# A change to a kernel

A Trainium2 kernel in raw Bass. Each change is traced through the code before it is run; then its result is given, and at the end why.

## The inputs

From the reference program:

~~~python
D_MODEL = 1024
BATCH = 1
SEQ = 512
DEPTH = 1
D_MIX = D_MODEL
D_POOL = D_MIX // 2
POOL_WINDOWS = (2, 4, 8, 16)
N_POOL_GROUPS = len(POOL_WINDOWS)
POOL_GROUP = D_POOL // N_POOL_GROUPS
D_SSM = D_MIX - D_POOL
SSM_GROUP = 16
N_SSM_GROUPS = D_SSM // SSM_GROUP
SSM_STATE = 64
N_DIR = 2
DT_MIN = 0.001
DT_MAX = 0.1
N_EXPERT_GROUPS = 4
EXPERTS_PER_GROUP = 8
TOP_K_IN_GROUP = 2
D_EXPERT = D_MODEL // 4
D_PLE = 256
RMS_EPS = 1e-6
kernel_name = 'hymba_pool_s5_hmoe_block'
F32 = jnp.float32
~~~

The reference program's inputs, by name, type and shape:

~~~text
x: float32 [1, 512, 1024]
p: float32 [1, 1, 512, 256]
g_mix: float32 [1, 1024]
w_in: float32 [1, 1024, 1024]
pool_w: float32 [1, 4, 128, 128]
pool_scale: float32 [1, 512]
ssm_a_re: float32 [1, 2, 32, 64]
ssm_a_im: float32 [1, 2, 32, 64]
ssm_log_dt: float32 [1, 2, 32]
ssm_b_re: float32 [1, 2, 32, 64, 16]
ssm_b_im: float32 [1, 2, 32, 64, 16]
ssm_c_re: float32 [1, 2, 32, 16, 64]
ssm_c_im: float32 [1, 2, 32, 16, 64]
ssm_d: float32 [1, 512]
glu_w: float32 [1, 512, 512]
glu_b: float32 [1, 512]
w_out: float32 [1, 1024, 1024]
g_ffn: float32 [1, 1024]
router_grp_w: float32 [1, 1024, 4]
router_grp_b: float32 [1, 4]
router_exp_w: float32 [1, 4, 1024, 8]
router_exp_b: float32 [1, 4, 8]
exp_w_gate: float32 [1, 4, 8, 1024, 256]
exp_w_up: float32 [1, 4, 8, 1024, 256]
exp_w_down: float32 [1, 4, 8, 256, 1024]
g_ple: float32 [1, 1024]
ple_gate_w: float32 [1, 1024, 1024]
ple_gate_b: float32 [1, 1024]
ple_proj_w: float32 [1, 256, 1024]
g_final: float32 [1024]
~~~

## The kernel

This version passes the check below. Parts that the changes do not touch are left out, as marked.

~~~python
from contextlib import ExitStack
import concourse.bass as bass
import numpy as np
from concourse import mybir
ALU = mybir.AluOpType
ACT = mybir.ActivationFunctionType
AX = mybir.AxisListType
F32 = mybir.dt.float32
I32 = mybir.dt.int32
P = 128
T = 512
DM = 1024
# ... lines 13 to 27 left out
NE = NG * NEG
# ... lines 29 to 31 left out
CAP = 64
# ... lines 33 to 35 left out
LOADS = 8
# ... lines 37 to 45 left out
def constants():
# ... lines 47 to 61 left out
    place = np.broadcast_to((np.arange(P) % CAP).astype(np.float32), (P, P))
    return np.ascontiguousarray(np.concatenate([ident, tri, ones, edge, number, lower, pair, half, place], 1),
# ... lines 64 to 72 left out
def least(eng, sem, value):
    if isinstance(value, int) and value <= 0:
        return
    eng.wait_ge(sem, value)
class Chain:
    def __init__(self, eng, sem):
        self.eng, self.sem, self.n = eng, sem, 0
# ... lines 80 to 83 left out
    def settle(self):
        self.eng.wait_ge(self.sem, self.n)
def build(nc, A, out):
    ctx = ExitStack()
    with ctx:
# ... lines 89 to 150 left out
        Q = {"oh": M_XG, "X1": M_XT + DM, "X30": M_XT + DM, "X31": M_XT + DM + NT * P}
        q = 2 * DM
        for name, n in (("pr", NT * 32), ("pa", 2 * NT * 32), ("px", NT * 32), ("gm", NT), ("d4", NT * 4), ("e4", NT * 4), ("gs", NT), ("gp", NT),
                        ("g1", NT * 4), ("g2", NT), ("goh", NT * 4), ("sel", NT * 8),
                        ("m1", NT), ("q1", NT * 8), ("q2", NT), ("oh1", NT * 8), ("s2", NT * 8), ("m2", NT),
                        ("q3", NT * 8), ("q4", NT), ("oh2", NT * 8), ("df", NT), ("ex", NT), ("dn", NT),
                        ("M1", NT * 32), ("M2", NT * 32), ("MS", NT * 32), ("rk", 2 * NT), ("rk30", NT), ("rk31", NT), ("wt", 2 * NT),
                        ("rh", 2 * NT * 32), ("pm", 2 * NT),
                        ("wb", 2 * NT), ("pb", 2 * NT * 32), ("r1", NT), ("r2", NT), ("e1", NT), ("e2", NT), ("mx", 1)):
            Q[name] = q
            q += n
        assert q <= 4096
        z_d = scratch("z_d", [P, G * NCH])
        k_d = scratch("k_d", [G * CH, 15 * CH])
        v_d = scratch("v_d", [T, DM])
        tbl_d = scratch("tbl_d", [T * NE, 1], I32)
        pairs_d = scratch("pairs_d", [4 * T, DM // 2])
        ld_c, ld_small, ld_vec, ld_win0, ld_win1, ld_b, ld_craw, ld_poolw = (
            sem(n) for n in ("ld_c", "ld_small", "ld_vec", "ld_win0", "ld_win1", "ld_b", "ld_craw", "ld_poolw"))
        ld_x = [sem(f"ld_x{t}") for t in range(NT)]
        ld_wout0, ld_wlow, ld_wout1, ld_glu, ld_ppw, ld_wple, ld_fin = (
            sem(n) for n in ("ld_wout0", "ld_wlow", "ld_wout1", "ld_glu", "ld_ppw", "ld_wple", "ld_fin"))
        gu_ready = [sem(f"gu_ready{k}") for k in range(LOADS)]
        down_ready = [sem(f"down_ready{k}") for k in range(LOADS)]
        h_back = sem("h_back")
        half_in, x1_done = sem("half_in"), sem("x1_done")
        cmb_ps = sem("cmb_ps")
        dve_step, pool_step = sem("dve_step"), sem("pool_step")
        ss_done, rms_root, rstd_done, turned_ps, ut_done = (
            sem(n) for n in ("ss_done", "rms_root", "rstd_done", "turned_ps", "ut_done"))
        xn_done, ld_winb = sem("xn_done"), sem("ld_winb")
        c_ps, c_done, early, ld_dt, lam_red, lam_sin, lam_done, lam_ps = (
            sem(n) for n in ("c_ps", "c_done", "early", "ld_dt", "lam_red", "lam_sin",
                             "lam_done", "lam_ps"))
        ld_gain, kb_done = sem("ld_gain"), sem("kb_done")
        pow_done, pin_done = sem("pow_done"), sem("pin_done")
        win_ps, zs_done, zs_stored = sem("win_ps"), sem("zs_done"), sem("zs_stored")
        u_ready = [sem(f"u_ready{m}") for m in range(NB)]
        w_built, wt_ps, wt_done, e_ps, e_done = (
            sem(n) for n in ("w_built", "wt_ps", "wt_done", "e_ps", "e_done"))
        cw_built, k_ps, k_done, k_stored, toep_ready, tu_done = (
            sem(n) for n in ("cw_built", "k_ps", "k_done", "k_stored", "toep_ready", "tu_done"))
        zp_ps, zp_done, diff_done, a_ps, a_done, wo0_ps, wo0_sb, wo0_done = (
            sem(n) for n in ("zp_ps", "zp_done", "diff_done", "a_ps", "a_done", "wo0_ps", "wo0_sb", "wo0_done"))
        scan_a, scan_b, xo_fwd, xo_bwd, y_ps, y_even, y_odd, yt_ps = (
            sem(n) for n in ("scan_a", "scan_b", "xo_fwd", "xo_bwd", "y_ps", "y_even", "y_odd", "yt_ps"))
        yd_done, zg_done, glu_ps, gate_done, cat_done, wo1_ps, h_done = (
            sem(n) for n in ("yd_done", "zg_done", "glu_ps", "gate_done", "cat_done", "wo1_ps", "h_done"))
        v_done, log_ps, logit_sb = sem("v_done"), sem("log_ps"), sem("logit_sb")
        v_stored = [sem("v_stored_lo"), sem("v_stored_hi")]
        pick_lo = sem("pick_lo")
        d4_done, ex_done, mask_done, rank_ps, place_done, tbl_ps, slot_done, tbl_filled, tbl_set, idx_done = (
            sem(n) for n in ("d4_done", "ex_done", "mask_done", "rank_ps", "place_done", "tbl_ps", "slot_done",
                             "tbl_filled", "tbl_set", "idx_done"))
        ppt_ps, ppt_sb, pp_ps, pp_done = sem("ppt_ps"), sem("ppt_sb"), sem("pp_ps"), sem("pp_done")
        xg_ready = [sem(f"xg_ready{k}") for k in range(XBUF)]
        ys_stored = [sem(f"ys_stored{k}") for k in range(YBUF)]
        xT_ps, xT_sb, gu_ps, sg_sb, hg_sb, hT_ps, hT_sb, dn_ps, dn_sb = (
            sem(n) for n in ("xT_ps", "xT_sb", "gu_ps", "sg_sb", "hg_sb", "hT_ps", "hT_sb", "dn_ps", "dn_sb"))
        o_w, o_tbl, o_idx, o_xg, o_st, o_turn = (sem("o_" + n) for n in ("w", "tbl", "idx", "xg", "st", "turn"))
        moe_done, eps_set = sem("moe_done"), sem("eps_set")
        ld_pairs = [sem(f"ld_pairs{t}") for t in range(NT)]
        comb, ld_wple1, gate_ps, gate_in, gate_sb, gated, fin_done = (
            sem(n) for n in ("comb", "ld_wple1", "gate_ps", "gate_in", "gate_sb", "gated", "fin_done"))
        stored, half_root = sem("stored"), sem("half_root")
        ident = at(cst, ALL, C_ID, [[1, P]])
        ident32 = at(cst, (0, 32), C_ID, [[1, 32]])
        B_PIN, B_TMP, B_WT = 2, 3, 4
        E_BANK = (6, 6, 6, 4)
        PS_A2, PS_T1, PS_T2 = 0, 4 * G, 6 * G
        K_BANK = (2, 1, 6, 7, 4, 5)
        Y_BANK, A_BANK, P_BANK = (0, 1, 2, 4), (5, 6, 7), (2, 4, 2, 4)
        YT_BANK, G_BANK = (3, 0, 5, 1), (2, 4, 7, 6)
        XO_CUT = (0, 12, 24, 36, 48, 58, NCH)
        ZP_ORDER, M_ORDER = (3, 2, 1, 0), (0, 2, 1, 3)
        def y_split(b):
            return (at(ring, ALL, R_Y + b // 2 * 2 * T + b % 2 * 4 * CH, [[CH, 4], [P, L], [1, CH]]),
                    at(bank[Y_BANK[b]], ALL, 0, [[P, 4], [CH, L], [1, CH]]))
        PP_BANK = (0, 6)
        P_ROWS, P_PROJ = 19, (21, 23, 25, 27)
# ... lines 231 to 244 stand in the diff
        E_PPW, E_PIN, E_PPT = 10 * PIECE, 11 * PIECE, 11 * PIECE + NT * DPLE
        NA = NT - 1
        E_WPLE = (8 * PIECE, 0)
        O_SLOT, O_Y = 3 * PIECE, (NE - 3) % YBUF
        E_S = E_PIN
        M_GF, M_BP = 4096, 5120
        def stores(e):
            return 16 * (e // YBUF + 2 * (e % YBUF == 2))
        x_d = A["x"].rearrange("b s d -> (b s) d")
        wg_d = A["exp_w_gate"].rearrange("l g e d f -> (l g e) d f")
        wu_d = A["exp_w_up"].rearrange("l g e d f -> (l g e) d f")
        wd_d = A["exp_w_down"].rearrange("l g e f d -> (l g e) f d")
        out_d = out.rearrange("b s d -> (b s) d")
        block = ctx.enter_context(nc.Block())
        def vcol(c):
            return at(vec, ALL, c, [[1, 1]])
        def lam(k):
            return at(ring, (0, G), R_LAM + k * P, [[1, P]])
        def most(eng):
            return eng.value_load(at(flag, (0, 1), 0, [[1, 1]]), min_val=0, max_val=T)
        def load_piece(eng, e, k, to, done):
            w = (wg_d, wu_d, wd_d)[k]
# ... lines 267 to 279 stand in the diff
                sp.dma_start(at(h, ALL, t * DM, [[1, DM]]), x_d[t * P:(t + 1) * P, :]).then_inc(ld_x[t], 16)
                if t == 1:
                    sp.dma_start(cst[:, :], A["consts"]).then_inc(ld_c, 16)
            for j, done in ((0, ld_win0), (KC // 2, ld_winb)):
                sp.dma_start(at(big, ALL, j * DP, [[DP, KC // 2], [1, DP]]),
                             dr(A["w_in"], DP + j * P * DM, [[DM, P], [P * DM, KC // 2], [1, DP]])).then_inc(done, 16)
            for n, name in enumerate(("ssm_b_re", "ssm_b_im")):
                for d in range(2):
                    sp.dma_start(at(ring, (d * NS, d * NS + NS), R_BRAW + n * G * CH, [[CH, G], [1, CH]]),
                                 dr(A[name], d * G * NS * CH, [[CH, NS], [NS * CH, G], [1, CH]])
                                 ).then_inc(ld_b, 16)
            for n, name in enumerate(("ssm_c_re", "ssm_c_im")):
                for d in range(2):
                    sp.dma_start(at(ring, ALL, R_CRAW + n * 4 * P + d * NS, [[P, NB], [1, NS]]),
                                 dr(A[name], d * G * CH * NS, [[NS, P], [GB * CH * NS, NB], [1, NS]])
                                 ).then_inc(ld_craw, 16)
            for n, name in enumerate(("pool_scale", "ssm_d", "glu_b")):
                sp.dma_start(at(vrow, (4 * n, 4 * n + 4), 0, [[1, P]]),
                             dr(A[name], 0, [[P, 4], [1, P]])).then_inc(ld_vec, 16)
            sp.dma_start(at(vec, ALL, V_FFN, [[1, KC]]), dr(A["g_ffn"], 0, [[KC, P], [1, KC]])).then_inc(ld_vec, 16)
            sp.dma_start(at(vrow, (12, 20), 0, [[1, P]]), dr(A["g_ple"], 0, [[P, KC], [1, P]])).then_inc(ld_vec, 16)
            sp.dma_start(at(vrow, (20, 28), 0, [[1, P]]), dr(A["g_ffn"], 0, [[P, KC], [1, P]])).then_inc(ld_vec, 16)
            sp.dma_start(at(big, ALL, KC * DP, [[DP, KC], [1, DP]]),
                         dr(A["w_in"], 0, [[DM, P], [P * DM, KC], [1, DP]])).then_inc(ld_win1, 16)
            sp.wait_ge(turned_ps, KC)
            sp.dma_start(at(moe, ALL, M_PW, [[P, 4], [1, P]]),
                         dr(A["pool_w"], 0, [[P, P], [P * P, 4], [1, P]])).then_inc(ld_poolw, 16)
            sp.dma_start(at(rw, ALL, 0, [[NG + NE, KC], [1, NG]]),
                         dr(A["router_grp_w"], 0, [[NG, P], [P * NG, KC], [1, NG]])).then_inc(ld_poolw, 16)
            for g in range(NG):
                sp.dma_start(at(rw, ALL, NG + g * NEG, [[NG + NE, KC], [1, NEG]]),
                             dr(A["router_exp_w"], g * DM * NEG, [[NEG, P], [P * NEG, KC], [1, NEG]])
                             ).then_inc(ld_poolw, 16)
            sp.dma_start(at(rbias, ALL, 0, [[1, NG]]), dr(A["router_grp_b"], 0, [[0, P], [1, NG]])
                         ).then_inc(ld_poolw, 16)
            sp.dma_start(at(rbias, ALL, NG, [[1, NE]]), dr(A["router_exp_b"], 0, [[0, P], [1, NE]])
                         ).then_inc(ld_poolw, 16)
            for m in range(NB):
                sp.wait_ge(zs_done, m + 1)
                for g in range(GB):
                    sp.dma_start(dr(z_d, (m * GB + g) * NCH, [[G * NCH, CH], [CH * G * NCH, L], [1, NCH]]),
                                 at(zbuf, (CH * g, CH * g + CH), Z_SSM + m * T, [[NCH, L], [1, NCH]])
                                 ).then_inc(zs_stored, 16)
                sp.wait_ge(zs_stored, 16 * GB * (m + 1))
                sp.dma_start(at(ring, ALL, R_U + m * T, [[1, T]]),
                             dr(z_d, m * T, [[G * NCH, P], [1, T]])).then_inc(u_ready[m], 16)
            sp.wait_ge(k_ps, 6)
            for c, done in ((2, ld_wout0), (0, ld_wlow)):
                sp.dma_start(at(big, ALL, c * DM, [[DM, 2], [1, DM]]),
                             dr(A["w_out"], c * P * DM, [[DM, P], [P * DM, 2], [1, DM]])).then_inc(done, 16)
            sp.wait_ge(k_done, 6)
            for hh in range(2):
                for row, slot, lag, n in ((0, 1, 8, 7), (CH, 2, 0, 7), (2 * CH, 0, 7, 1)):
                    p0 = hh * NS + row
                    sp.dma_start(dr(k_d, hh * 16 * CH * 15 * CH + lag * CH,
                                    [[15 * CH, CH], [CH * 15 * CH, 16], [1, n * CH]]),
                                 at(ring, (p0, p0 + CH), R_K + slot * CH, [[9 * CH, 16], [1, n * CH]])
                                 ).then_inc(k_stored, 16)
            sp.wait_ge(k_stored, 16 * 6)
            sp.wait_ge(cw_built, NB)
            for s in range(L):
                sp.dma_start(at(ring, (CH * s, CH * s + CH), R_T, [[P, G], [1, P]]),
                             dr(k_d, (L - 1 - s) * CH, [[15 * CH, CH], [CH * 15 * CH, G], [1, P]])
                             ).then_inc(toep_ready, 16)
            sp.wait_ge(zp_ps, NB)
            sp.dma_start(at(big, ALL, 4 * DM, [[DM, 4], [1, DM]]),
                         dr(A["w_out"], 4 * P * DM, [[DM, P], [P * DM, 4], [1, DM]])).then_inc(ld_wout1, 16)
            sp.wait_ge(tu_done, 1)
            sp.dma_start(at(ring, ALL, R_GLU, [[DP, 4], [1, DP]]),
                         dr(A["glu_w"], 0, [[DP, P], [P * DP, 4], [1, DP]])).then_inc(ld_glu, 16)
            sp.wait_ge(a_ps, NB)
            weights(sp, 17)
            sp.wait_ge(y_ps, NB)
            for p in range(4):
                weights(sp, p)
            sp.wait_ge(yt_ps, NB)
            for p in range(4, 6):
                weights(sp, p)
            sp.wait_ge(wo0_ps, 2 * NT)
            for p in (12, 13, 20):
                weights(sp, p)
            sp.wait_ge(yd_done, NB)
            weights(sp, 16)
            sp.wait_ge(cat_done, NB)
            for p in range(6, 12):
                weights(sp, p)
            sp.wait_ge(wo1_ps, 2 * NT)
            for p in (14, 15, 21):
                weights(sp, p)
            sp.wait_ge(v_stored[0], 32)
            sp.wait_ge(pick_lo, 1)
            weights(sp, 18)
            sp.wait_ge(v_stored[1], 32)
# ... lines 373 to 381 stand in the diff
                    sp.dma_start(at(ring, ALL, E_PPW, [[DM, 2], [1, DM]]),
                                 dr(A["ple_proj_w"], 0, [[DM, P], [P * DM, 2], [1, DM]])).then_inc(ld_ppw, 16)
                sp.wait_ge(gu_ps if k < 2 else dn_ps, e + 1)
                weights(sp, p)
            with sp.If(most(sp) > CAP):
                with sp.Fori(1, ROUNDS) as r:
                    with sp.Fori(0, NE) as e0:
                        e = sp.snap(e0 + 0)
                        turn = sp.snap((r - 1) * NE + e0 + 1)
                        sp.wait_ge(o_turn, turn)
                        for k in range(3):
                            load_piece(sp, e, k, (ring, O_SLOT + k * PIECE), o_w)
                sp.wait_ge(o_w, 48 * NE * (ROUNDS - 1))
                sp.wait_ge(dn_ps, NE * ROUNDS)
            with sp.Else():
                pass
            def load_gate(half, first, n, done):
                sp.dma_start(at(ring, ALL, E_WPLE[half] + first * 512, [[512, n], [1, 512]]),
                             dr(A["ple_gate_w"], first * P * DM + half * 512, [[DM, P], [P * DM, n], [1, 512]])
                             ).then_inc(done, 16)
            def load_pairs(t):
# ... lines 403 to 408 stand in the diff
            load_gate(0, 0, 4, ld_wple)
            sp.wait_ge(moe_done, 1)
            sp.wait_ge(dn_ps, NE - 1)
            load_pairs(0)
            load_gate(0, 4, 4, ld_wple)
            sp.wait_ge(gu_ps, NE)
            load_pairs(1)
            load_gate(1, 0, KC, ld_wple1)
            load_pairs(2)
            sp.wait_ge(dn_ps, NE)
            load_pairs(3)
            sp.dma_start(at(moe, ALL, M_BP, [[1, DM]]),
                         dr(A["ple_gate_b"], 0, [[0, P], [1, DM]])).then_inc(ld_fin, 16)
            sp.dma_start(at(moe, ALL, M_GF, [[1, DM]]),
                         dr(A["g_final"], 0, [[0, P], [1, DM]])).then_inc(ld_fin, 16)
            for t in range(NT - 1):
                sp.wait_ge(fin_done, t + 1)
                sp.dma_start(out_d[t * P:(t + 1) * P, :], at(ring, ALL, E_O + t * DM, [[1, DM]])
                             ).then_inc(stored, 16)
            t = NT - 1
            for n in range(2):
                sp.wait_ge(fin_done, NT + n)
                sp.dma_start(out_d[t * P:(t + 1) * P, n * 512:(n + 1) * 512],
                             at(ring, ALL, E_O + t * DM + n * 512, [[1, 512]])).then_inc(stored, 16)
            sp.wait_ge(stored, 16 * (NT + 1))
        @block.scalar
        def _(act):
            def copy(o, i, signal):
                act.activation(o, i, ACT.Copy).then_inc(signal, 1)
            def mean_root(src, junk, ss, t, done):
                act.activation(junk, src, ACT.Square, accum_out=at(small, ALL, ss + t, [[1, 1]])).then_inc(done, 1)
            def warm(k, function=ACT.Sqrt):
                act.activation(at(small, ALL, S_WARM + k, [[1, 1]]), at(small, ALL, S_EPS, [[1, 1]]), function)
            def take(j, gain):
                act.activation(at(ut, ALL, j * T, [[1, T]]), bank[j][:, :], ACT.Copy, scale=vcol(gain + j)
                               ).then_inc(ut_done, 1)
            act.dma_start(at(vrow, (32, 32 + KC), 0, [[1, P]]), dr(A["g_mix"], 0, [[P, KC], [1, P]])).then_inc(ld_gain, 16)
            for d in range(2):
                act.dma_start(at(ring, (0, G), R_LAM + 2 * P + d, [[1, 1]]),
                              dr(A["ssm_log_dt"], d * G, [[1, G], [1, 1]])).then_inc(ld_dt, 16)
            act.dma_start(at(ring, (0, G), R_LAM, [[NS, 2], [1, NS]]),
                          dr(A["ssm_a_re"], 0, [[NS, G], [G * NS, 2], [1, NS]])).then_inc(ld_dt, 16)
            act.dma_start(at(ring, (0, G), R_LAM + P, [[NS, 2], [1, NS]]),
                          dr(A["ssm_a_im"], 0, [[NS, G], [G * NS, 2], [1, NS]])).then_inc(ld_small, 16)
            act.wait_ge(eps_set, 1)
            warm(0, ACT.Sqrt)
            def x_squares(t):
                act.wait_ge(ld_x[t], 16)
                mean_root(at(h, ALL, t * DM, [[1, DM]]), at(moe, ALL, M_XN + t * DM, [[1, DM]]), S_SS, t, ss_done)
            def x_root(t):
                act.wait_ge(ss_done, t + 1)
                act.activation(at(small, ALL, S_RS + t, [[1, 1]]), at(small, ALL, S_SS + t, [[1, 1]]), ACT.Sqrt,
                               bias=at(small, ALL, S_EPS, [[1, 1]]), scale=1.0 / DM).then_inc(rms_root, 1)
            for t in range(NT):
                x_squares(t)
                x_root(t)
                if t == 1:
                    act.wait_ge(c_ps, 1)
                    copy(at(vec, ALL, V_MIX, [[1, KC]]), at(bank[7], ALL, (NT - 1) * P, [[1, KC]]), early)
            warm(1, ACT.Exp)
            act.wait_ge(ld_dt, 48)
            act.activation(at(ring, (0, G), R_LAM + 2 * P + 2, [[1, 2]]), at(ring, (0, G), R_LAM + 2 * P, [[1, 2]]),
                           ACT.Exp).then_inc(early, 1)
            act.wait_ge(early, 2)
            for d in range(2):
                act.activation(at(ring, (0, G), R_LAM + 4 * P + d * NS, [[1, NS]]),
                               at(ring, (0, G), R_LAM + d * NS, [[1, NS]]), ACT.Exp,
                               scale=at(ring, (0, G), R_LAM + 2 * P + 2 + d, [[1, 1]])).then_inc(early, 1)
            warm(2, ACT.Sin)
            for j in range(KC):
                act.wait_ge(turned_ps, j + 1)
                take(j, V_MIX)
                if j == 2:
                    act.wait_ge(lam_red, 1)
                    act.activation(lam(8), lam(7), ACT.Sin).then_inc(lam_sin, 1)
                    act.activation(lam(9), lam(7), ACT.Sin, scale=0.5).then_inc(lam_sin, 1)
            def zs_out(m):
                act.wait_ge(win_ps, m + 1)
                copy(at(zbuf, ALL, Z_SSM + m * T, [[1, NCH], [NCH, L]]),
                     at(bank[m % 2], ALL, 0, [[L, NCH], [1, L]]), zs_done)
# ... lines 489 to 624 left out
            def y_out(e):
                act.wait_ge(dn_ps, e + 1)
# ... lines 627 to 641 left out
            for e in range(NE):
# ... lines 643 to 646 left out
                if e in P_PROJ:
                    for n in range(2):
                        pp_out(2 * P_PROJ.index(e) + n)
# ... lines 650 to 653 left out
            with act.If(most(act) > CAP):
                act.wait_ge(dn_sb, NE)
                with act.Fori(1, ROUNDS) as r:
                    with act.Fori(0, NE) as e:
# ... lines 658 to 662 left out
                        act.wait_ge(dn_ps, count)
# ... lines 664 to 705 left out
        def _(dve):
# ... lines 707 to 1058 left out
            def step(e):
# ... lines 1060 to 1062 left out
                least(dve, dn_ps, e - 1)
# ... lines 1064 to 1190 left out
        def _(pool):
# ... lines 1192 to 1274 left out
            def rows_in(k, index, done):
                pool.indirect_dma_start(at(moe, ALL, M_XG + k * DM, [[1, DM]]), None, v_d,
                                        bass.IndirectOffsetOnAxis(ap=index, axis=0),
                                        bounds_check=T - 1, oob_is_err=False).then_inc(done, 16)
            def rows_out(k, index, done):
                pool.indirect_dma_start(pairs, bass.IndirectOffsetOnAxis(ap=index, axis=0),
# ... lines 1281 to 1308 left out
            with pool.If(most(pool) > CAP):
# ... lines 1310 to 1315 left out
                with pool.Fori(1, ROUNDS) as r:
                    with pool.Fori(0, NE) as e:
# ... lines 1318 to 1321 left out
                        place = pool.snap(r * (CAP * NE))
                        pool.wait_ge(o_turn, turn)
                        for k in range(2):
                            pool.dma_start(at(tblw, (k * CAP, (k + 1) * CAP), 0, [[1, NE]]),
                                           dr(tbl_d, place, [[NE, CAP], [1, NE]])).then_inc(o_tbl, 16)
# ... lines 1327 to 1343 left out
        def _(pe):
# ... lines 1345 to 1595 left out
            wout1(4)
            wout1(5)
            turned(1)
            logits(0)
            turned(2)
            logits(1)
            logits(2)
            wout1(6)
            wout1(7)
            turned(NA)
            logits(NA)
            picked(0)
            picked(1)
            rank(1)
            picked(2)
            picked(NA)
            def table():
                pe.wait_ge(place_done, 1)
                for n in range(2 * NT):
                    got = mm(bank[6][:, 0:NE], at(moe, ALL, Q["oh"] + n * P, [[1, P]]),
                             at(moe, ALL, Q["rh"] + n * NE, [[1, NE]]), n == 0, n == 2 * NT - 1)
                got.then_inc(tbl_ps, 1)
            def p_rows():
                pe.wait_ge(ld_ppw, 32)
                pe.wait_ge(xT_sb, P_ROWS + 3)
                for k in range(NT):
                    for j in range(2):
                        rows = pe.transpose(bank[PP_BANK[j]][:, k * P:(k + 1) * P], rv(E_PIN + k * DPLE + j * P, P), ident)
                rows.then_inc(ppt_ps, 1)
            def proj(e, n):
                t, half = n // 2, n % 2
                pe.wait_ge(ppt_sb, 4)
                pe.wait_ge(xT_sb, e + 3)
                for j in range(2):
                    got = mm(bank[PP_BANK[n % 2]][:, :], rv(E_PPT + j * T + t * P, P),
                             rv(E_PPW + j * DM + half * 512, 512), j == 0, j == 1)
                got.then_inc(pp_ps, 1)
            def slots(x):
                pe.wait_ge(x1_done, 4 if x == NE - 1 else 3)
                for t in range(NT):
                    got = pe.transpose(bank[7 if x == NE - 1 else 1][:, t * P:(t + 1) * P], at(moe, ALL, Q[f"X{x}"] + t * P, [[1, P]]), ident)
                got.then_inc(ppt_ps, 1)
            def combined(t):
                for n in range(2):
                    parts = (n * CAP, (n + 1) * CAP)
                    for x in (NE - 2, NE - 1):
                        turned = (at(ring, parts, E_S + t * P, [[1, P]]) if x == NE - 1 else
                                  at(small, parts, S_S30 + t * P, [[1, P]]) if t < 2 else at(rw, parts, (t - 2) * P, [[1, P]]))
                        got = mm(bank[2 * t + n][:, :], turned, at(moe, parts, M_Y + x % YBUF * 512, [[1, 512]]),
                                 x == NE - 2, x == NE - 1, True)
                    got.then_inc(cmb_ps, 1)
            def x_rows(k):
                for j in range(KC):
                    last = pe.transpose(bank[j // 4 * 6][:, (j % 4) * P:(j % 4 + 1) * P],
                                        at(moe, ALL, M_XG + k * DM + j, [[KC, P]]), ident)
                    if j % 4 == 3:
                        last.then_inc(xT_ps, 1)
            def gate_up(k, odd, gate_w, up_w, dst, rows=0, between=None):
                for j in range(KC):
                    if rows and j % 4 == 0:
                        pe.wait_ge(xT_sb, rows - 1 + j // 4)
                    if between and j == 4:
                        between()
                    for n, w in enumerate((gate_w, up_w)):
                        last = mm(bank[dst][n * CAP:(n + 1) * CAP, 0:DE],
                                  at(moe, ALL, M_XT + k * DM + j * P + odd * CAP, [[1, CAP]]),
                                  at(w[0], ALL, w[1] + j * DE, [[1, DE]]), j == 0, j == KC - 1)
                return last
            def h_rows():
                return pe.transpose(bank[3][:, 0:P], vrow[:, :], ident)
            def down(k, w, dst):
                for j in range(2):
                    for n in range(2):
                        last = mm(bank[dst][n * CAP:(n + 1) * CAP, :], at(moe, ALL, M_HT + k * P + j * CAP, [[1, CAP]]),
                                  at(w[0], ALL, w[1] + j * DM + n * 512, [[1, 512]]), j == 0, j == 1)
                return last
            def x_step(q):
                pe.wait_ge(xg_ready[q % XBUF], (q + 1) // XBUF * 16)
                least(pe, xT_sb, 2 * q)
                x_rows(q % XBUF)
# ... lines 1676 to 1682 stand in the diff
                least(pe, hT_sb, e)
                h_rows().then_inc(hT_ps, 1)
            def down_step(e):
# ... lines 1686 to 1692 stand in the diff
            down_step(0)
            slots(NE - 1)
            slots(NE - 2)
            h_step(1)
            x_step(1)
            pe.wait_ge(ppt_sb, 2)
            for e in range(1, NE):
                if e > 1:
                    h_step(e)
                if e % 2 == 0 and e + 2 < NE:
                    if e == P_ROWS + 1:
                        pe.wait_ge(ppt_sb, 4)
                    if e - 1 in P_PROJ:
                        pe.wait_ge(pp_done, 2 * P_PROJ.index(e - 1) + 2)
                    x_step(e // 2 + 1)
                if e + 1 < NE:
                    gu_step(e + 1)
                if e == P_ROWS:
                    p_rows()
                if e in P_PROJ:
                    for n in range(2):
                        proj(e, 2 * P_PROJ.index(e) + n)
                down_step(e)
            pe.wait_ge(slot_done, 1)
            with pe.If(most(pe) > CAP):
                with pe.Fori(1, ROUNDS) as r:
                    with pe.Fori(0, NE) as e:
                        turn = pe.snap((r - 1) * NE + e + 1)
                        count = pe.snap(turn + NE)
                        x_count = pe.snap(turn * 2 + NE)
                        h_count = pe.snap(turn * 2 + 2 * NE)
                        dma16 = pe.snap(turn * 16)
                        dma48 = pe.snap(turn * 48)
                        pe.wait_ge(o_xg, dma16)
                        x_rows(0)
                        pe.wait_ge(xT_sb, x_count)
                        pe.wait_ge(o_w, dma48)
                        gate_up(0, 0, (ring, O_SLOT), (ring, O_SLOT + PIECE), 1).then_inc(gu_ps, 1)
                        pe.wait_ge(hg_sb, h_count)
                        h_rows().then_inc(hT_ps, 1)
                        pe.wait_ge(hT_sb, count)
                        down(0, (ring, O_SLOT + 2 * PIECE), 4).then_inc(dn_ps, 1)
                pe.wait_ge(dn_sb, NE * ROUNDS)
            with pe.Else():
                pass
            pe.wait_ge(ppt_sb, 5)
            pe.wait_ge(dn_sb, NE)
            for t in range(NT):
                combined(t)
            def gate(n):
                t, half = n // 2, n % 2
                for j in range(KC):
                    if j % 4 == 0:
                        pe.wait_ge(ut_done, KC + 2 * NT + 2 * t + 1 + j // 4)
                    last = mm(bank[n][:, :], at(ut, ALL, j * T + t * P, [[1, P]]), rv(E_WPLE[half] + j * 512, 512),
                              j == 0, j == KC - 1)
                last.then_inc(gate_ps, 1)
            def turned_h(t):
                for n in range(2):
                    pe.wait_ge(comb, 6 * t + n + 5)
                    for j in range(4 * n, 4 * n + 4):
                        last = pe.transpose(bank[2 * t + n][:, (j % 4) * P:(j % 4 + 1) * P],
                                            at(h, ALL, t * DM + j * P, [[1, P]]), ident)
                    last.then_inc(turned_ps, 1)
            turned_h(0)
            pe.wait_ge(ld_wple, 32)
            for t in range(NT):
                gate(2 * t)
                if t + 1 < NT:
                    turned_h(t + 1)
                pe.wait_ge(ld_wple1, 16)
                gate(2 * t + 1)
_INS = ["x", "p", "g_mix", "w_in", "pool_w", "pool_scale", "ssm_a_re", "ssm_a_im", "ssm_log_dt", "ssm_b_re",
        "ssm_b_im", "ssm_c_re", "ssm_c_im", "ssm_d", "glu_w", "glu_b", "w_out", "g_ffn", "router_grp_w",
        "router_grp_b", "router_exp_w", "router_exp_b", "exp_w_gate", "exp_w_up", "exp_w_down", "g_ple",
        "ple_gate_w", "ple_gate_b", "ple_proj_w", "g_final"]
def kernel(**inputs):
    import concourse.bacc as _bacc
    from concourse.bass_utils import run_bass_kernel_spmd as _run
    nc = _bacc.Bacc("TRN2", target_bir_lowering=False, num_devices=1)
# ... lines 1773 to 1783 left out
~~~

## The check

Each version is built for the chip and then run in the instruction-level simulator with its race detector on. The run must end, and the outputs must be finite and agree with the reference within bounds. A version can fail by a data race, a semaphore race, a deadlock, NaN or inf, wrong values, a read of memory that it has not written, or a refusal by the build. The simulator fills memory that was never written with NaN and refuses most reads of bytes that still belong to an earlier tile.

## Change 1, to the kernel above

~~~diff
--- before.py
+++ after.py
@@ -231,14 +231,15 @@
         H_BANK = (0, 2, 4, 2)
         ROOT3 = tuple(NT + t + 1 for t in range(NT))
         ROOT4 = tuple(2 * NT + t + 1 for t in range(NT))
+        ORDER = [(0, 0), (0, 1)] + [x for e in range(NE - 1) for x in ((e + 1, 0), (e + 1, 1), (e, 2))] + [(NE - 1, 2)]
         SPOT, AFTER = list(range(NPIECE)), [None] * NPIECE
         for q in range(3 * NE):
             kept = (SPOT[q] in (10, 11) and q >= NPIECE) or (SPOT[q] in (16, 17) and q >= 52)
             if len(SPOT) < 3 * NE and not kept:
                 SPOT.append(SPOT[q])
                 AFTER.append(q)
-        def place(p):
-            i = SPOT[p]
+        def place(e, k):
+            i = SPOT[ORDER.index((e, k))]
             return ((ring, i * PIECE) if i < 12 else (big, (i - 12) * PIECE) if i < 16 else
                     (zbuf, (i - 16) * PIECE) if i < 18 else (h, (i - 18) * PIECE) if i < 20 else (ut, (i - 20) * PIECE))
         E_RN, E_SG, E_O = 2 * PIECE, 4 * PIECE, 2 * PIECE
@@ -267,13 +268,13 @@
             eng.dma_start(at(to[0], ALL, to[1], [[1, PIECE]]),
                           w[e].rearrange("(p j) f -> p (j f)", p=P)).then_inc(done, 16)
         def weights(eng, p):
-            e, k = p // 3, p % 3
+            e, k = ORDER[p]
             if e < 2 and k < 2:
-                to, w = place(p), (wg_d, wu_d)[k]
+                to, w = place(e, k), (wg_d, wu_d)[k]
                 eng.dma_start(at(to[0], ALL, to[1], [[DE, KC], [1, DE]]),
                               w[e].rearrange("(j p) f -> p j f", p=P)).then_inc(gu_ready[e], 16)
                 return
-            load_piece(eng, e, k, place(p), gu_ready[e % LOADS] if k < 2 else down_ready[e % LOADS])
+            load_piece(eng, e, k, place(e, k), gu_ready[e % LOADS] if k < 2 else down_ready[e % LOADS])
         @block.sync
         def _(sp):
             for t in range(NT):
@@ -373,9 +374,8 @@
             sp.wait_ge(xT_ps, 2)
             weights(sp, 19)
             for p in range(NPIECE, 3 * NE):
-                e, k = AFTER[p] // 3, AFTER[p] % 3
+                e, k = ORDER[AFTER[p]]
                 if AFTER[p] == 34:
-                    sp.wait_ge(dn_ps, 11)
                     sp.wait_ge(gu_ps, 12)
                     sp.dma_start(at(ring, ALL, E_PIN, [[DPLE, NT], [1, DPLE]]),
                                  dr(A["p"], 0, [[DPLE, P], [P * DPLE, NT], [1, DPLE]])).then_inc(ld_ppw, 16)
@@ -403,6 +403,7 @@
                 sp.dma_start(at(big, ALL, t * 2 * DM, [[1, 2 * DM]]),
                              dr(pairs_d, t * P * 2 * DM, [[2 * DM, P], [1, 2 * DM]])).then_inc(ld_pairs[t], 16)
             sp.wait_ge(gu_ps, NE - 5)
+            sp.wait_ge(dn_ps, NE - 6)
             sp.dma_start(at(h, ALL, 0, [[DM, NT], [1, DM]]),
                          dr(v_d, 0, [[DM, P], [P * DM, NT], [1, DM]])).then_inc(h_back, 16)
             sp.wait_ge(gu_ps, NE - 1)
@@ -1676,7 +1677,7 @@
             def gu_step(e, between=None):
                 pe.wait_ge(gu_ready[e % LOADS], (e // LOADS + 1) * 32)
                 least(pe, hg_sb, 2 * (e - 1))
-                gate_up(e // 2 % 2, e % 2, place(3 * e), place(3 * e + 1), 1 + e % 2, e // 2 * 2 + 2,
+                gate_up(e // 2 % 2, e % 2, place(e, 0), place(e, 1), 1 + e % 2, e // 2 * 2 + 2,
                         between).then_inc(gu_ps, 1)
             def h_step(e):
                 pe.wait_ge(hg_sb, 2 * e + 2)
@@ -1686,7 +1687,7 @@
                 pe.wait_ge(hT_sb, e + 1)
                 pe.wait_ge(down_ready[e % LOADS], (e // LOADS + 1) * 16)
                 least(pe, dn_sb, e - 1)
-                down(e % 2, place(3 * e + 2), 4 + e % 2).then_inc(dn_ps, 1)
+                down(e % 2, place(e, 2), 4 + e % 2).then_inc(dn_ps, 1)
             gu_step(0, table)
             h_step(0)
             gu_step(1)
~~~

### Trace

1. Hunks in order.
   - Hunk 1 adds `ORDER`, a list of (expert, kind) pairs, and makes `place` take (e, k) through `SPOT[ORDER.index((e, k))]`. It touches the slots in ring, big, zbuf, h and ut.
   - Hunk 2 makes `weights` take (e, k) from `ORDER[p]`. It touches gu_ready and down_ready.
   - Hunk 3 takes the reuse wait from `ORDER[AFTER[p]]` and drops `sp.wait_ge(dn_ps, 11)` before the loads into E_PIN and E_PPW.
   - Hunk 4 adds `sp.wait_ge(dn_ps, NE - 6)` before the reload of h.
   - Hunks 5 and 6 change the `place` calls in `gu_step` and `down_step`.

2. Is `ORDER` complete? It has 2 + 3*31 + 1 = 96 entries with NE = 32. Position 2+3e is (e+1,0), 3+3e is (e+1,1), 4+3e is (e,2), and 95 is (31,2). The first entries are (0,0) (0,1) (1,0) (1,1) (0,2) (2,0) (2,1) (1,2). Each pair occurs once, so `index` is unambiguous. Loader and reader both go through `place(e, k)`, so they agree on addresses. The special `(j p)` layout is still keyed on `e < 2 and k < 2`.

3. PE consumes in the order gu(0), gu(1), down(0), then for each e gu(e+1), down(e). That is exactly `ORDER`. The slots span 12 + 4 + 2 + 2 + 2 = 22 places, so NPIECE is taken as 22.

4. Slot map by hand.
   - p = 22..43 reuse q = 0..21.
   - p = 44..53 reuse q = 22..31.
   - q = 32 and 33 (slots 10 and 11) are kept.
   - p = 54..73 reuse q = 34..53, and p = 74..77 reuse q = 54..57.
   - q = 58 and 59 (slots 16 and 17) are kept.
   - p = 78..95 reuse q = 60..77, ending on slots 18..21, 0..9 and 12..15.

5. Does the initial fill land in memory still in use? For p < 22, `SPOT[p] = p`, and `place(*ORDER[p])` gives that same slot, so each `weights(sp, p)` writes the same bytes behind the same wait as before. The printed calls cover 17, 0–3, 4–5, 12, 13, 20, 16, 6–11, 14, 15, 21, 18 and 19, which are all 22. Piece size is unchanged at 2048 elements.

6. Reuse waits.
   - p = 22 waits for ORDER[0] = (0,0): `gu_ps` 1.
   - p = 26 waits for ORDER[4] = (0,2): `dn_ps` 1.
   - p = 54 waits for ORDER[34] = (10,2): `dn_ps` 11.
   - p = 95 waits for ORDER[77] = (26,0): `gu_ps` 27.

   Each is the completion of the matmuls that read the slot. `sp.wait_ge(gu_ps if k < 2 else dn_ps, e + 1)` closes this hazard.

7. Could a gu_ready wait be met by the wrong increments? Experts e and e+8 share one semaphore. (8,0) is p = 23 and waits on ORDER[1] = (0,1), `gu_ps` 1, which follows the wait in gu_step(0). In general (e+8,0) is p = 23+3e and waits on position 1+3e = (e-1,2), `dn_ps` e. Down(e-1) stands after gu(e) on PE, so the wait of expert e has already passed. (e+8,1) waits on (e+1,0), which is later still. After the kept slots the distance shrinks from 22 to 20 and then 18, so the waited piece is later yet. No mixing is possible.

8. The same question for down_ready. (e+8,2) is p = 28+3e and waits on position 6+3e = (e+2,1), `gu_ps` e+3. Gu(e+2) is issued in the trip after down(e), so down(e) has passed its wait `(e // LOADS + 1) * 16`. The initial fill holds gu of experts 0..7 and down of 0..5, with no shared residue.

9. Can SP and PE wait on each other? Load p waits for consumption of a position at least 18 below p, and consuming position q needs only loads up to q + 1 (a gate piece waits for its up piece too), since PE follows `ORDER`. The PLE load at `AFTER[p] == 34` falls on p = 54 and waits on gu(11), needing position 33 at most. p_rows needs `ld_ppw` at e = 19, after gu(20), and position 60 lies after 54 in SP's queue. There is no cycle.

10. Is the removed `dn_ps` 11 missed? E_PPW is slot 10, last used by q = 32. E_PIN and E_PPT are slot 11, last used by q = 33. ORDER[32] = (11,0) and ORDER[33] = (11,1), both read by gu_step(11). `sp.wait_ge(gu_ps, 12)` covers both. Formerly q = 32 was (10,2), which needed the dropped wait.

11. The h reload overwrites slots 18 and 19, last used by q = 78 and 79. ORDER[78] = (26,1) needs `gu_ps` 27, and ORDER[79] = (25,2) needs `dn_ps` 26. The lines wait for NE-5 = 27 and NE-6 = 26. The new wait is exactly the one required.

12. The gate halves.
    - Slot 8 ends on q = 90 = (30,1): `gu_ps` 31, matching `gu_ps, NE - 1`.
    - Slot 9 ends on q = 91 = (29,2): `dn_ps` 30, inside `dn_ps, NE - 1`.
    - Slots 0 and 1 end on q = 82 = (26,2) and 83 = (28,0), long past when half 1 is loaded after `gu_ps` 32.

13. load_pairs writes big, slots 12..15, q = 92..95 = (31,0), (31,1), (30,2), (31,2). load_pairs(0) has only `gu_ps` 31 and `dn_ps` 31 in front, yet slot 12 is read by gu(31), which raises `gu_ps` to 32. Is that a race? In the trip e = 30, `gu_step(e + 1)` precedes `down_step(e)`, so the increment to `dn_ps` 31 sits on a matmul after all of gu(31). The Trainium skill's TensorE page states that matmuls start and complete in program order, and that an increment on the last one therefore covers the earlier ones. The read is finished. load_pairs(1) has `gu_ps` 32 for (31,1), load_pairs(2) has `dn_ps` 31 for (30,2), and load_pairs(3) has `dn_ps` 32 for (31,2).

14. zbuf's last pieces are now q = 58 = (18,2) and q = 59 = (20,0), formerly (19,1) and (19,2). The writers into zbuf afterwards are not printed. If they are `pp_out`, which starts at e = 21 after proj, PE has by then run gu(22), two after gu(20). The printed lines show nothing earlier.

15. Remaining places. Slots 20 and 21 in ut end on (27,0) and (27,1), before any final-stage use. The final-stage E_RN, E_SG and E_O slots 2..5 end on pieces of experts 27 to 29. Their writers are left out, though E_O is stored only after fin_done. The overflow loads use slots 3..5 behind `o_turn`, whose increments are not printed. The pool's local `place` and the one in `constants` are separate names. PSUM banks and matmul shapes are untouched.

16. SP reads the flag after `gu_ps` 27 where formerly `dn_ps` 26 was the last wait. p = 94 gives `dn_ps` 25. The flag's writer is left out, and the shift is under one expert's step, deep into the expert loop.

17. Weighing: every slot's new last reader is covered by a printed wait. The riskiest access is load_pairs(0) over the slot of (31,0), closed by `sp.wait_ge(dn_ps, NE - 1)` together with gu(31) preceding down(30) on PE. What remains is the unseen users of zbuf and the flag. The forecast is that the version passes.

Verdict before the run: it passes the check (chance of passing: 91 in 100).

### Result

The version passed the check. It also gave the right result on a Trainium2 chip.

## Why change 1 passed

A near version failed with a data race:

~~~text
RaceCondition: Single-core race (core 0)
WRITE(h) without proper synchronization with prior op READ(h) which is PE instruction #1316, but this WRITE is only synchronized with PE instructions through #1309. The current op is SDMA packets on HWDGE queue of SP (qSPDynamicHW) engines 0,1,2,3,4,5,6,7,8,9,10,11,12,13,14,15 (#182 on engine 0).
Prior Instruction I-4563 :  PE Matmult out=[dt.float32@bank5_set:[[512, 64], [1, 512]]] in=[dt.float32@h_set+3072:[[4096, 128], [1, 512]], dt.float32@moe_set+2496:[[6144, 128], [1, 64]]] start_tensor_calc=False stop_tensor_calc=True tile_size=(128, 64) tile_position=(0, 0) 
[cut]
~~~

From that version to this one:

~~~diff
--- before.py
+++ after.py
@@ -404,4 +404,5 @@
                              dr(pairs_d, t * P * 2 * DM, [[2 * DM, P], [1, 2 * DM]])).then_inc(ld_pairs[t], 16)
             sp.wait_ge(gu_ps, NE - 5)
+            sp.wait_ge(dn_ps, NE - 6)
             sp.dma_start(at(h, ALL, 0, [[DM, NT], [1, DM]]),
                          dr(v_d, 0, [[DM, P], [P * DM, NT], [1, DM]])).then_inc(h_back, 16)
~~~

The likeliest break was the reload of `h`. Its slots 18 and 19 are last filled by positions 78 and 79, which under `ORDER` are (26,1) and (25,2). In trip e = 25, PE issues `gu_step(e + 1)` before `down_step(e)`. So `sp.wait_ge(gu_ps, NE - 5)`, 27, proves gu(26) finished but leaves down(25) outstanding. `sp.wait_ge(dn_ps, NE - 6)`, 26, covers down(25).

The near version lacks only that line, and its message names the pair. The read is PE #1316, I-4563, into bank5 (odd e, from `4 + e % 2`) at `h_set+3072`. That is slot 19 at 2048 plus `j*DM` of 1024 with n = 0, so it is a matmul of down(25). The write to `h` is an SP DMA, synchronized with PE only through #1309.

Before the change, positions 78 and 79 were (26,0) and (26,1), so `gu_ps` 27 alone sufficed.

The deciding rule comes from the code and the message: an overwrite must wait for the slot's actual last reader. The TensorE page's in-order completion of matmuls makes a count on a group's last matmul cover that group and every earlier one, but not a later one.

The trace in hindsight. Step 11 decided it: it derives (26,1) and (25,2), hence `gu_ps` 27 and `dn_ps` 26, and the near version confirms that wait is needed. The last step ranks `load_pairs(0)` as riskiest instead; step 13's matmul order closes that access.

One false detail, in step 13: "has only `gu_ps` 31 and `dn_ps` 31 in front". `sp.wait_ge(moe_done, 1)` also stands before that DMA, just ahead of the `dn_ps` wait. The conclusion is unaffected.

Step 3 takes `NPIECE` as 22 from the places that `place` spans; its definition is not printed. Steps 14, 15 and 16 rest on left-out writers of `zbuf`, the final-stage slots and the flag, so step 17's "every slot's new last reader is covered by a printed wait" says too much. The pass settles those doubts for the simulator, and the separate chip run gave the right result.

To carry over. When the load order of slot-recycled weight pieces changes, recompute which piece last occupies each slot, and check that every later overwrite of that memory waits on a count that covers that piece's reader, here `dn_ps` as well as `gu_ps`.
